# A change to a kernel

A Trainium2 kernel in Tile. Each change is traced through the code before it is run; then its result is given, and at the end why.

## The inputs

From the reference program:

~~~python
D_MODEL = 2048
BATCH = 1
SEQ = 256
DEPTH = 1
HG_HEADS = 16
HG_KDIM = 128
HG_VDIM = 128
HG_WIDTH = HG_HEADS * HG_KDIM
HG_CHUNK = 64
ATTN_GROUPS = ((128, 1), (512, 4), (2048, 16))
ATTN_HEADS_PER_GROUP = 4
HEAD_DIM = 128
ATTN_WIDTH = len(ATTN_GROUPS) * ATTN_HEADS_PER_GROUP * HEAD_DIM
ATTN_OUT = ATTN_HEADS_PER_GROUP * HEAD_DIM
ROPE_THETA = 10000.0
D_FF = 5632
CONV_WIDTH = 3
NORM_EPS = 1e-6
NEG_INF = -1e30
IN_COLS = 4 * HG_WIDTH + 3 * ATTN_WIDTH + 2 * D_MODEL
kernel_name = "hybrid_hgrn2_dilated_attn_convffn"
_drawn_inputs = setup_inputs
def setup_inputs(seed: int = 0) -> dict:
    key = jax.random.key(seed)
    ks = jax.random.split(key, 14)
    nrm = jax.random.normal
    f32 = jnp.float32
    return {
        'x': nrm(ks[0], (BATCH, SEQ, D_MODEL), f32),
        'norm1_g': 1.0 + 0.02 * nrm(ks[1], (DEPTH, D_MODEL), f32),
        'w_in': nrm(ks[2], (DEPTH, D_MODEL, IN_COLS), f32) * D_MODEL ** -0.5,
        'hg_lb_param': 0.5 * nrm(ks[3], (DEPTH + 1, HG_WIDTH), f32),
        'hg_norm_g': 1.0 + 0.02 * nrm(ks[4], (DEPTH, HG_VDIM), f32),
        'w_proj_a': nrm(ks[5], (DEPTH, HG_WIDTH, D_MODEL), f32) * HG_WIDTH ** -0.5,
        'w_proj_b': nrm(ks[6], (DEPTH, ATTN_OUT, D_MODEL), f32) * ATTN_OUT ** -0.5,
        'w_out': nrm(ks[7], (DEPTH, D_MODEL, D_MODEL), f32) * D_MODEL ** -0.5,
        'norm2_g': 1.0 + 0.02 * nrm(ks[8], (DEPTH, D_MODEL), f32),
        'w_up': nrm(ks[9], (DEPTH, D_MODEL, 2 * D_FF), f32) * D_MODEL ** -0.5,
        'conv_w': nrm(ks[10], (DEPTH, CONV_WIDTH, 2 * D_FF), f32) * CONV_WIDTH ** -0.5,
        'conv_b': 0.01 * nrm(ks[11], (DEPTH, 2 * D_FF), f32),
        'w_down': nrm(ks[12], (DEPTH, D_FF, D_MODEL), f32) * D_FF ** -0.5,
        'norm_f_g': 1.0 + 0.02 * nrm(ks[13], (D_MODEL,), f32),
    }
def setup_inputs(seed=0):
    import zlib
    import numpy as np
    out = dict(_drawn_inputs(seed))
    spreads = {}
    factors = {'norm1_g': 4.896,
     'hg_lb_param': 2.831,
     'hg_norm_g': 7.983,
     'norm2_g': 15.652,
     'conv_b': 30.554,
     'norm_f_g': 7.728}
    for name, (base, spread) in spreads.items():
        noise = np.random.default_rng([zlib.crc32(name.encode()), seed]).standard_normal(out[name].shape)
        drawn = base * np.exp(spread * noise) if base else spread * noise
        out[name] = __import__('jax').numpy.asarray(drawn.astype(out[name].dtype))
    for name, factor in factors.items():
        out[name] = (out[name] * factor).astype(out[name].dtype)
    return out
~~~

## The kernel

This version passes the check below.

~~~python
import math
from collections import deque
from contextlib import ExitStack, contextmanager
import numpy as np
import concourse.bass as bass
import concourse.tile as tile
from concourse import mybir
from concourse._compat import with_exitstack
F32 = mybir.dt.float32
F32R = mybir.dt.float32r
U8 = mybir.dt.uint8
AF = mybir.ActivationFunctionType
ALU = mybir.AluOpType
AX = mybir.AxisListType
P = 128
T = 256
D = 2048
KD = D // P
NJ = D // 512
NH = 16
HG = 4
NGRP = NH // HG
C = HG * T
AG = 3
AH = 4
DFF = 5632
NFF = DFF // P
FB = 4
NBLK = NFF // FB
PARTS = ((0, 6), (6, NBLK))
EPS = 1e-6
UNIT = 16
LOOKAHEAD = 2
SIDE_US = 1.8
WARM = 12
START_X = {0: ((2, 4),), 1: ((4, 8),), 2: ((8, 12),), 3: ((12, 16),)}
def stream_spec():
    spec = []
    def stat(name, col, k0, nk):
        for k in range(k0, k0 + nk):
            spec.append((name, k * P, col))
    def mov(name, col, k0, nk):
        for k in range(k0, k0 + nk):
            for c in range(4):
                spec.append((name, k * P, col + c * P))
    o_q, o_f, o_i, o_g = 0, 2048, 4096, 6144
    o_aq, o_ak, o_av, o_ga, o_gb = 8192, 9728, 11264, 12800, 14848
    for k in range(KD):
        for base in (o_av, o_aq):
            for c in range(AH):
                spec.append(("w_in", k * P, base + c * P))
    for h in range(AH):
        stat("w_in", o_ak + h * P, 0, KD)
    for j in range(1, AG):
        for base in (o_aq, o_ak):
            for h in range(AH):
                stat("w_in", base + (j * AH + h) * P, 0, KD)
        mov("w_in", o_av + j * 512, 0, KD)
    for g in range(NGRP):
        for base in (o_f, o_q):
            for h in range(HG):
                stat("w_in", base + (g * HG + h) * P, 0, KD)
        mov("w_in", o_i + g * 512, 0, KD)
        mov("w_in", o_g + g * 512, 0, KD)
    for base in (o_ga, o_gb):
        for j in range(NJ):
            mov("w_in", base + j * 512, 0, KD)
    for j in range(NJ):
        mov("w_proj_b", j * 512, 0, AH)
        mov("w_proj_a", j * 512, 0, KD)
    for j in range(NJ):
        mov("w_out", j * 512, 0, KD)
    for b0, b1 in PARTS:
        for b in range(b0, b1):
            mov("w_up", b * 512, 0, KD)
            mov("w_up", DFF + b * 512, 0, KD)
        for j in range(NJ):
            mov("w_down", j * 512, b0 * FB, (b1 - b0) * FB)
    assert len(spec) % UNIT == 0
    return spec
NUNITS = len(stream_spec()) // UNIT
ORDER = np.concatenate([np.arange(P), np.arange(T - 1, P - 1, -1)])
def block_mask(b):
    p = np.arange(P)[:, None]
    m = np.repeat(np.arange(2), P // 2)[None, :]
    n = np.tile(np.repeat(np.arange(P // (2 * b)), b), 2)[None, :]
    return ((p // (2 * b) == n) & ((p // b) % 2 == m)).astype(np.float32)
LEVELS = (1, 2, 4, 8, 16, 32, 64)
def constants():
    half = P // 2
    inv = np.exp(np.float32(-math.log(10000.0)) * np.arange(half, dtype=np.float32) * np.float32(2.0 / P))
    ang = np.arange(T, dtype=np.float32)[:, None] * inv.astype(np.float32)[None, :]
    cos, sin = np.cos(ang).T, np.sin(ang).T
    rope = np.stack([np.concatenate([cos, cos], 0), np.concatenate([-sin, sin], 0)], 1).astype(np.float32)
    t, s = ORDER[:, None], ORDER[None, :]
    am = []
    for window, dil in ((128, 1), (512, 4), (2048, 16)):
        ok = (t >= s) & ((t - s) % dil == 0) & ((t - s) // dil <= window // dil)
        am.append(np.where(ok, 0.0, -1e30).astype(np.float32))
    levels = [block_mask(b) for b in LEVELS]
    return {
        "c_rope": np.ascontiguousarray(rope[:, :, ORDER]),
        "c_mask0": np.stack([a[:P, :P] for a in am], 1),
        "c_mask1": np.stack([a[P:, :] for a in am], 1),
        "c_level": np.concatenate(levels + [np.eye(P, dtype=np.float32)], 1),
    }
PARAMS = [
    ("g2", KD), ("lb0", NH), ("lb1", NH), ("hn", 1),
    ("cw0", 2 * NFF), ("cw1", 2 * NFF), ("cw2", 2 * NFF), ("cb", 2 * NFF),
]
POFF = {}
_o = 0
for _n, _w in PARAMS:
    POFF[_n] = (_o, _w)
    _o += _w
NPAR = _o
@with_exitstack
def hybrid_block(ctx, tc, x_p, x_t, weights, g1, gf, params, c_rope, c_mask0, c_mask1, c_level, out):
    nc = tc.nc
    vec, act, pe = nc.vector, nc.scalar, nc.tensor
    const = ctx.enter_context(tc.tile_pool(name="const", bufs=1))
    wp = ctx.enter_context(tc.tile_pool(name="wp", bufs=1))
    sb = ctx.enter_context(tc.tile_pool(name="sb", bufs=1))
    psm = ctx.enter_context(tc.tile_pool(name="psm", bufs=4, space=bass.MemoryType.PSUM))
    pss = ctx.enter_context(tc.tile_pool(name="pss", bufs=4, space=bass.MemoryType.PSUM))
    def w4(shape, name, dt=F32):
        n = math.prod(shape)
        t = sb.tile([P, (4096 + 64) // (1 if dt == U8 else 4)], dt, tag="w4", name=name, bufs=28)[:, :n]
        names = "abcd"[: len(shape)]
        return t.rearrange(f"p ({' '.join(names)}) -> p {' '.join(names)}", **dict(zip(names, shape)))
    def w1(name, n=T, dt=F32):
        return sb.tile([P, n], dt, tag="w1", name=name, bufs=12)
    def small(shape, name, tag, bufs=2):
        return sb.tile([P] + list(shape), F32, tag=tag, name=name, bufs=bufs)
    def main_bank(name):
        return psm.tile([P, 512], F32, tag="mm", name=name)
    def side_bank(name):
        return pss.tile([P, 512], F32, tag="sd", name=name)
    g1s = const.tile([P, KD], F32, name="g1s")
    ones = const.tile([P, P], F32, name="ones")
    nc.gpsimd.memset(ones, 1.0)
    eps = const.tile([P, 1], F32, name="eps")
    nc.gpsimd.memset(eps, EPS)
    c15 = const.tile([P, 1], F32, name="c15")
    nc.gpsimd.memset(c15, 1.5)
    par = const.tile([P, NPAR], F32, name="par")
    rope = const.tile([P, 2, T], F32, name="rope")
    ident = const.tile([P, P], F32, name="ident")
    def pc(name, i=0):
        return par[:, POFF[name][0] + i : POFF[name][0] + i + 1]
    raws, splits = {}, {}
    last = [None, None]
    @contextmanager
    def in_turn(*instructions):
        with ExitStack() as stack:
            for i in instructions:
                stack.enter_context(tc.issue_after(i.ins))
            yield
    xt = [w4([4, T], f"xt{q}") for q in range(4)]
    def load_x(k0, k1):
        for q in range(k0 // 4, (k1 - 1) // 4 + 1):
            a, b = max(k0, 4 * q), min(k1, 4 * q + 4)
            nc.sync.dma_start(xt[q][:, a - 4 * q : b - 4 * q, :], x_p[:, a:b, :])
    def load(u):
        if u >= NUNITS or u in raws:
            return
        r = wp.tile([P, UNIT * P], F32, tag="raw", name=f"raw{u}", bufs=3)
        n = (4, 2)[u] if u < 2 else 1
        w = UNIT * P // n
        for q in range(n):
            nc.sync.dma_start(r[:, q * w : (q + 1) * w], weights[u, :, q * w : (q + 1) * w])
        raws[u] = r
        for k0, k1 in START_X.get(u, ()):
            load_x(k0, k1)
        if u == 3:
            nc.sync.dma_start(ident, c_level[:, len(LEVELS) * P :])
            nc.sync.dma_start(rope, c_rope)
            nc.sync.dma_start(par, params)
    xu = [w4([2, 2, T], f"xu{i}", F32R) for i in range(KD // 2)]
    def x_pair(k):
        return xu[k // 2][:, k % 2].rearrange("p a t -> p (a t)")
    def split_x(k):
        src, dst, g = xt[k // 4][:, k % 4], xu[k // 2][:, k % 2], g1s[:, k : k + 1]
        act.activation(dst[:, 0], src, AF.Copy, scale=g)
        vec.scalar_tensor_tensor(dst[:, 1], src, g, dst[:, 0].bitcast(F32), op0=ALU.mult, op1=ALU.subtract)
    def split(u):
        if u >= NUNITS or u in splits:
            return
        load(u)
        parts = []
        half = UNIT * P // 2
        for s in range(2):
            hi = wp.tile([P, half], F32R, tag="hi", name=f"hi{u}_{s}", bufs=4)
            lo = wp.tile([P, half], F32R, tag="lo", name=f"lo{u}_{s}", bufs=4)
            n = 2 if u == 0 else 1
            w = half // n
            for q in range(n):
                raw = raws[u][:, s * half + q * w : s * half + (q + 1) * w]
                if u < KD // 2 and q == 0:
                    split_x(2 * u + s)
                last[0] = act.activation(hi[:, q * w : (q + 1) * w], raw, AF.Copy)
                last[1] = vec.tensor_tensor(lo[:, q * w : (q + 1) * w], raw, hi[:, q * w : (q + 1) * w].bitcast(F32), op=ALU.subtract)
            parts.append((hi, lo))
        splits[u] = parts
    ones_r = const.tile([P, P], F32R, name="ones_r")
    vec.tensor_copy(ones_r, ones)
    warm = side_bank("warm")
    for _ in range(WARM):
        pe.matmul(warm[:, :P], ones, ones, start=True, stop=True)
    pos = [0]
    side = deque()
    debt = [0.0]
    def pump(us):
        debt[0] += us
        while side and debt[0] > 0:
            try:
                debt[0] -= next(side[0])
            except StopIteration:
                side.popleft()
        if not side:
            debt[0] = min(debt[0], 0.0)
    def drain():
        while side:
            for _ in side[0]:
                pass
            side.popleft()
        debt[0] = 0.0
    def next_tiles(n):
        i = pos[0]
        u, r = divmod(i, UNIT)
        if r == 0:
            for v in range(u, u + LOOKAHEAD + 1):
                split(v)
            load(u + LOOKAHEAD + 1)
            pump(SIDE_US)
        h, q = divmod(r, UNIT // 2)
        hi, lo = splits[u][h]
        pos[0] += n
        return hi[:, q * P : (q + n) * P], lo[:, q * P : (q + n) * P]
    def tile_step(ps, pairs, k, nk):
        hi, lo = next_tiles(1)
        pair = pairs(k)
        pe.matmul(ps, hi, pair, start=(k == 0), stop=False, skip_group_check=True)
        pe.matmul(ps[:, T:], lo, pair[:, :T], start=False, stop=(k == nk - 1), skip_group_check=True)
    def stationary(pairs, nk, name):
        ps = main_bank(name)
        for k in range(nk):
            tile_step(ps, pairs, k, nk)
        return ps
    def summed(ps, dst, name):
        t = w1(name)
        act.activation(t, ps[:, T:], AF.Copy)
        vec.tensor_tensor(dst, ps[:, :T], t, op=ALU.add)
    def split_pair(dst, src):
        act.activation(dst[:, 0], src, AF.Copy)
        vec.tensor_tensor(dst[:, 1], src, dst[:, 0].bitcast(F32), op=ALU.subtract)
    def newton_rsqrt(r, v, s):
        act.activation(s, v, AF.Sqrt)
        vec.reciprocal(r, s)
        vec.tensor_tensor(s, r, r, op=ALU.mult)
        vec.scalar_tensor_tensor(s, v, -0.5, s, op0=ALU.mult, op1=ALU.mult)
        vec.scalar_tensor_tensor(r, s, 1.5, r, op0=ALU.add, op1=ALU.mult)
    def rsqrt_rows(ssq, n, r, name):
        ps = side_bank(f"{name}_ps")
        pe.matmul(ps[:, :T], ones, ssq, start=True, stop=True)
        v = w1(f"{name}_v")
        vec.tensor_scalar(v, ps[:, :T], 1.0 / n, EPS, op0=ALU.mult, op1=ALU.add)
        newton_rsqrt(r, v, w1(f"{name}_s"))
    ssq = w1("ssq1")
    rst = const.tile([P, 2], F32, name="rst")
    rstd = const.tile([P, T], F32, name="rstd1")
    def first_norm():
        for q in range(4):
            sq = w4([4, T], f"sq{q}")
            act.activation(sq, xt[q], AF.Square)
            r = w1("ssqp", T) if q else ssq
            vec.tensor_reduce(r, sq.rearrange("p k t -> p t k"), axis=AX.X, op=ALU.add)
            if q:
                vec.tensor_tensor(ssq, ssq, r, op=ALU.add)
            yield 1.7
        rsqrt_rows(ssq, D, rstd, "rstd1")
        yield 4.0
        for i in range(2):
            vec.tensor_tensor(rope[:, i], rope[:, i], rstd, op=ALU.mult)
        ps = side_bank("rt")
        for m in range(2):
            pe.transpose(ps[:, m * P : (m + 1) * P], rstd[:, m * P : (m + 1) * P], ident)
        for m in range(2):
            vec.tensor_copy(rst[:, m : m + 1], ps[:, m * P : m * P + 1])
        with in_turn(*last):
            lower_bounds()
        yield 2.0
    lbm = const.tile([P, NH], F32, name="lbm")
    lbe = const.tile([P, 2, NH], F32, name="lbe")
    lb = const.tile([P, 2, NH], F32, name="lb")
    def lower_bounds():
        l0 = par[:, POFF["lb0"][0] : POFF["lb0"][0] + NH]
        l1 = par[:, POFF["lb1"][0] : POFF["lb1"][0] + NH]
        vec.tensor_tensor(lbm, l0, l1, op=ALU.max)
        vec.tensor_tensor(lbe[:, 0], l0, lbm, op=ALU.subtract)
        vec.tensor_tensor(lbe[:, 1], l1, lbm, op=ALU.subtract)
        act.activation(lbe, lbe, AF.Exp)
        vec.tensor_tensor(lbm, lbe[:, 0], lbe[:, 1], op=ALU.add)
        vec.reciprocal(lbm, lbm)
        vec.tensor_tensor(lb[:, 0], lbe[:, 0], lbm, op=ALU.mult)
        vec.tensor_scalar(lb[:, 1], lb[:, 0], -1.0, 1.0, op0=ALU.mult, op1=ALU.add)
    side.append(first_norm())
    def moving_step(pst, parts, k, k0, nk):
        hi, lo = next_tiles(4)
        for m in range(2):
            xh, xl = parts(k, m)
            pe.matmul(pst[m], xl, hi, start=(k == k0), stop=False)
            pe.matmul(pst[m], xh, hi, start=False, stop=False)
            pe.matmul(pst[m], xh, lo, start=False, stop=(k == k0 + nk - 1))
    def moving(parts, k0, nk, name):
        pst = [main_bank(f"{name}_{m}") for m in range(2)]
        for k in range(k0, k0 + nk):
            moving_step(pst, parts, k, k0, nk)
        return pst
    def x_parts(k, m):
        pair = x_pair(k)
        return pair[:, m * P : (m + 1) * P], pair[:, T + m * P : T + (m + 1) * P]
    def normed(pst, dst):
        for m in range(2):
            act.activation(dst[:, m], pst[m], AF.Copy, scale=rst[:, m : m + 1])
    def sig(pst, dst):
        for m in range(2):
            act.activation(dst[:, m], pst[m], AF.Sigmoid, scale=rst[:, m : m + 1])
    aq, ak, av = [], [], []
    def rope_side(raw, dst, name):
        xs = w4([AH, T], f"xs_{name}")
        nc.gpsimd.dma_start(xs[0:64], raw[64:128])
        nc.gpsimd.dma_start(xs[64:128], raw[0:64])
        cosr = rope[:, 0:1].to_broadcast([P, AH, T])
        sinr = rope[:, 1:2].to_broadcast([P, AH, T])
        vec.tensor_tensor(dst, raw, cosr, op=ALU.mult)
        yield 1.2
        vec.tensor_tensor(xs, xs, sinr, op=ALU.mult)
        yield 1.2
        vec.tensor_tensor(dst, dst, xs, op=ALU.add)
        yield 1.2
    def attention_in(j, nm, banks=None):
        raw = w4([AH, T], f"a{nm}raw{j}")
        for h in range(AH):
            ps = banks[h] if banks else stationary(x_pair, KD, f"a{nm}{j}_{h}")
            summed(ps, raw[:, h], f"a{nm}t{j}_{h}")
        dst = w4([AH, T], f"a{nm}{j}")
        side.append(rope_side(raw, dst, f"{nm}{j}"))
        return dst
    v0 = w4([2, 512], "av0")
    vps = [main_bank(f"avp0_{m}") for m in range(2)]
    qps = [(main_bank if h < 2 else side_bank)(f"aqp0_{h}") for h in range(AH)]
    with tc.manual_schedule(engines={mybir.EngineType.Activation, mybir.EngineType.DVE, mybir.EngineType.SP}):
        load_x(0, 2)
        nc.sync.dma_start(g1s, g1)
        for k in range(KD):
            moving_step(vps, x_parts, k, 0, KD)
            for h in range(AH):
                tile_step(qps[h], x_pair, k, KD)
        drain()
    normed(vps, v0)
    aq.append(attention_in(0, "q", qps))
    ak.append(attention_in(0, "k"))
    av.append(v0)
    for j in range(1, AG):
        aq.append(attention_in(j, "q"))
        ak.append(attention_in(j, "k"))
        v = w4([2, 512], f"av{j}")
        normed(moving(x_parts, 0, KD, f"avp{j}"), v)
        av.append(v)
    mask0, mask1 = w4([AG, P], "mask0"), w4([AG, T], "mask1")
    nc.gpsimd.dma_start(mask0, c_mask0)
    nc.gpsimd.dma_start(mask1, c_mask1)
    ob = [w4([2, 2, T], f"ob{i}", F32R) for i in range(2)]
    scale = float(P) ** -0.5
    def attention_side():
        for h in range(AH):
            pts = []
            for m in range(2):
                w = P * (m + 1)
                sm = w4([AG * w], f"sm{h}_{m}")
                banks = [(0, 3)] if m == 0 else [(0, 2), (2, 3)]
                for lo_j, hi_j in banks:
                    ps = side_bank(f"sc{h}_{m}_{lo_j}")
                    n = (hi_j - lo_j) * w
                    for j in range(lo_j, hi_j):
                        pe.matmul(ps[:, (j - lo_j) * w : (j - lo_j + 1) * w], aq[j][:, h, m * P : (m + 1) * P], ak[j][:, h, :w], start=True, stop=True)
                    vec.tensor_tensor(
                        sm[:, lo_j * w : lo_j * w + n].rearrange("p (g t) -> p g t", t=w),
                        ps[:, :n].rearrange("p (g t) -> p g t", t=w),
                        (mask0, mask1)[m][:, lo_j:hi_j],
                        op=ALU.add,
                    )
                    yield n / 960 + 0.1
                mx = small([1], f"mx{h}_{m}", "mx", 4)
                vec.tensor_reduce(mx, sm, axis=AX.X, op=ALU.max)
                vec.tensor_scalar(mx, mx, -scale, None, op0=ALU.mult)
                z = small([1], f"az{h}_{m}", "az", 4)
                act.activation(sm, sm, AF.Exp, bias=mx, scale=scale, accum_out=z)
                zi = small([1], f"azi{h}_{m}", "azi", 4)
                vec.reciprocal(zi, z)
                yield AG * w / 960 + 0.3
                vec.tensor_scalar(sm, sm, zi, None, op0=ALU.mult)
                yield AG * w / 1920 + 0.1
                pt = w4([AG * (m + 1), P], f"pt{h}_{m}")
                nblk = AG * (m + 1)
                for b0 in range(0, nblk, 3):
                    ps = side_bank(f"tr{h}_{m}_{b0}")
                    for b in range(b0, b0 + 3):
                        pe.transpose(ps[:, (b - b0) * P : (b - b0 + 1) * P], sm[:, b * P : (b + 1) * P], ident)
                    act.activation(pt[:, b0 : b0 + 3].rearrange("p a b -> p (a b)"), ps[:, : 3 * P], AF.Copy)
                yield 0.1
                pts.append(pt)
            po = side_bank(f"po{h}")
            for j in range(AG):
                vj = av[j][:, :, h * P : (h + 1) * P]
                pe.matmul(po[:, 0:P], vj[:, 0], pts[0][:, j], start=(j == 0), stop=(j == AG - 1))
            for j in range(AG):
                vj = av[j][:, :, h * P : (h + 1) * P]
                for sblk in range(2):
                    pe.matmul(po[:, P:T], vj[:, sblk], pts[1][:, 2 * j + sblk], start=(j == 0 and sblk == 0), stop=(j == AG - 1 and sblk == 1))
            t = w1(f"aot{h}")
            act.activation(t, po[:, :T], AF.Copy)
            split_pair(ob[h // 2][:, h % 2], t)
            yield 0.4
    side.append(attention_side())
    NL = len(LEVELS)
    lev = w4([NL, 2, 64], "lev")
    nc.gpsimd.dma_start(lev, c_level[:, : NL * P].rearrange("p (l m t) -> p l m t", l=NL, m=2))
    cu = w4([NL, 2, HG, 64], "cu", U8)
    for li in range(NL):
        with in_turn(last[0]):
            act.activation(cu[:, li], lev[:, li, :, None, :].to_broadcast([P, 2, HG, 64]), AF.Copy)
    ad = w4([2, HG, P], "ad")
    ot = {}
    def pick(t, offset, *dims):
        a = t[:]
        return bass.AP(tensor=a.tensor, offset=a.offset + offset, ap=[list(a.ap[0])] + [list(d) for d in dims])
    M = HG * P
    def earlier(t, b):
        return pick(t, 0, (M + b, 2), (2 * b, M // (2 * b)), (1, b))
    def later(t, b):
        return pick(t, b, (M - b, 2), (2 * b, M // (2 * b)), (1, b))
    def hgrn_side(g, f, k, q, gt, v):
        qp = w4([2, HG, P], f"qp{g}")
        vec.tensor_tensor(qp, q, k, op=ALU.mult)
        yield 1.2
        for m in range(2):
            pr = w4([2, M], f"pr{g}_{m}", F32R)
            qm = qp[:, m].rearrange("p h t -> p (h t)")
            act.activation(pr[:, 0], qm, AF.Copy)
            vec.tensor_tensor(pr[:, 1], qm, pr[:, 0].bitcast(F32), op=ALU.subtract)
            yield 0.6
            ps = side_bank(f"dg{g}_{m}")
            pe.matmul(ps, ones_r, pr[:, 0], start=True, stop=False)
            pe.matmul(ps, ones_r, pr[:, 1], start=False, stop=True)
            vec.tensor_tensor(
                ad[:, m], ident[:, None, :].to_broadcast([P, HG, P]), ps.rearrange("p (h t) -> p h t", h=HG), op=ALU.mult
            )
            yield 0.6
        vec.tensor_tensor(qp, q, f, op=ALU.mult)
        yield 1.2
        tot, nt = f, 2 * M
        for li, b in enumerate(LEVELS):
            ps = side_bank(f"lv{g}_{b}")
            psv = ps.rearrange("p (m h t) -> p m h t", m=2, h=HG)
            ks = sb.tile([P, M], F32, tag="o2", name=f"ks{g}_{b}", bufs=6)
            act.activation(
                ks.rearrange("p (n a b) -> p n a b", a=2, b=b),
                pick(k, 0, (2 * b, M // (2 * b)), (M + b, 2), (1, b)),
                AF.Copy,
            )
            for h in range(HG):
                qs = pick(qp, h * P + b, (M - b, 2), (2 * b, P // (2 * b)), (1, b))
                pe.matmul(psv[:, :, h], ks[:, h * P : (h + 1) * P], qs, start=True, stop=True)
            four_d = "p (m n b) -> p m n b"
            vec.copy_predicated(
                later(ad, b),
                cu[:, li].rearrange("p m h t -> p (m h t)").rearrange(four_d, m=2, b=b),
                ps.rearrange(four_d, m=2, b=b),
            )
            yield 0.6
            half = nt // 2
            te = pick(tot, 0, (half + 1, 2), (2, half // 2), (0, b))
            tl = pick(tot, 1, (half - 1, 2), (2, half // 2), (0, b))
            vec.tensor_tensor(later(qp, b), later(qp, b), te, op=ALU.mult)
            yield 0.6
            vec.tensor_tensor(earlier(k, b), earlier(k, b), tl, op=ALU.mult)
            yield 0.6
            if b < 64:
                new = sb.tile([P, half], F32, tag=f"tot{b}", name=f"tot{g}_{b}", bufs=1)
                vec.tensor_tensor(new, pick(tot, 0, (2, half)), pick(tot, 1, (2, half)), op=ALU.mult)
                tot, nt = new, half
                yield 0.3
        ps = side_bank(f"lv{g}_128")
        for h in range(HG):
            pe.matmul(ps[:, h * P : (h + 1) * P], k[:, 0, h], qp[:, 1, h], start=True, stop=True)
        a01 = sb.tile([P, HG, P], F32, tag="a01", name=f"a01_{g}", bufs=1)
        act.activation(a01.rearrange("p h t -> p (h t)"), ps, AF.Copy)
        yield 0.1
        for m in range(2):
            po = side_bank(f"ho{g}_{m}")
            for h in range(HG):
                dst, cols = po[:, h * P : (h + 1) * P], slice(h * P, (h + 1) * P)
                if m:
                    pe.matmul(dst, a01[:, h], v[:, 0, cols], start=True, stop=False)
                pe.matmul(dst, ad[:, m, h], v[:, m, cols], start=(m == 0), stop=True)
            sq = sb.tile([P, M], F32, tag="o2", name=f"osq{g}_{m}", bufs=6)
            act.activation(sq, po, AF.Square)
            ss = small([HG], f"oss{g}_{m}", "oss")
            vec.tensor_reduce(ss, sq.rearrange("p (h v) -> p h v", h=HG), axis=AX.X, op=ALU.add)
            yield 0.7
            sd = small([HG], f"osd{g}_{m}", "osd")
            act.activation(sd, ss, AF.Sqrt, bias=eps, scale=1.0 / P)
            vec.reciprocal(sd, sd)
            o1 = sb.tile([P, HG, P], F32, tag="o2", name=f"oo{g}_{m}", bufs=6)
            vec.tensor_tensor(
                o1, po.rearrange("p (h v) -> p h v", h=HG), sd[:, :, None].to_broadcast([P, HG, P]), op=ALU.mult
            )
            yield 0.9
            o1 = o1.rearrange("p h v -> p (h v)")
            vec.tensor_tensor(o1, o1, gt[:, m], op=ALU.mult)
            yield 0.7
            pt = side_bank(f"ott{g}_{m}")
            for h in range(HG):
                pe.transpose(pt[:, h * P : (h + 1) * P], o1[:, h * P : (h + 1) * P], ident)
            pt = pt.rearrange("p (h t) -> p h t", h=HG)
            og = w4([HG, 2, P], f"ot{g}_{m}", F32R)
            act.activation(og[:, :, 0], pt, AF.Copy, scale=pc("hn"))
            vec.scalar_tensor_tensor(og[:, :, 1], pt, pc("hn"), og[:, :, 0].bitcast(F32), op0=ALU.mult, op1=ALU.subtract)
            yield 0.7
            ot[g, m] = og
    def halves(a):
        return a.rearrange("p (m t) -> p m t", m=2)
    def four(name, by_half=False):
        t = w4([2, HG, P] if by_half else [HG, T], name)
        for h in range(HG):
            ps = stationary(x_pair, KD, f"{name}p{h}")
            if by_half:
                second = w1(f"{name}t{h}")
                act.activation(second, ps[:, T:], AF.Copy)
                vec.tensor_tensor(t[:, :, h], halves(ps[:, :T]), halves(second), op=ALU.add)
            else:
                summed(ps, t[:, h], f"{name}t{h}")
        if by_half:
            r = halves(rstd)[:, :, None, :].to_broadcast([P, 2, HG, P])
        else:
            r = rstd[:, None, :].to_broadcast([P, HG, T])
        vec.tensor_tensor(t, t, r, op=ALU.mult)
        return t
    def silu(t, name):
        s = w4(list(t.shape[1:]), name)
        act.activation(s, t, AF.Sigmoid)
        vec.tensor_tensor(t, t, s, op=ALU.mult)
    for g in range(NGRP):
        z = four(f"z{g}", True)
        f = w4([2, HG, P], f"f{g}")
        act.activation(f, z, AF.Sigmoid)
        act.activation(z, z, AF.Sigmoid, scale=-1.0)
        for h in range(HG):
            i = g * HG + h
            vec.tensor_scalar(f[:, :, h], f[:, :, h], lb[:, 1, i : i + 1], lb[:, 0, i : i + 1], op0=ALU.mult, op1=ALU.add)
            vec.tensor_scalar(z[:, :, h], z[:, :, h], lb[:, 1, i : i + 1], None, op0=ALU.mult)
        q = four(f"q{g}", True)
        silu(q, f"qs{g}")
        v = w4([2, 512], f"v{g}")
        normed(moving(x_parts, 0, KD, f"vp{g}"), v)
        gt = w4([2, 512], f"g{g}")
        pst = moving(x_parts, 0, KD, f"gp{g}")
        sig(pst, gt)
        for m in range(2):
            vec.scalar_tensor_tensor(gt[:, m], pst[m], rst[:, m : m + 1], gt[:, m], op0=ALU.mult, op1=ALU.mult)
        side.append(hgrn_side(g, f, z, q, gt, v))
    eg = []
    for n in range(2):
        for j in range(NJ):
            t = w4([2, 512], f"eg{n}_{j}")
            sig(moving(x_parts, 0, KD, f"egp{n}_{j}"), t)
            eg.append(t)
    drain()
    def ob_parts(k, m):
        pair = ob[k // 2][:, k % 2].rearrange("p a t -> p (a t)")
        return pair[:, m * P : (m + 1) * P], pair[:, T + m * P : T + (m + 1) * P]
    def ot_parts(k, m):
        og = ot[k // HG, m]
        return og[:, k % HG, 0], og[:, k % HG, 1]
    mixed = [[w4([4, 2, P], f"mix{j}_{m}", F32R) for m in range(2)] for j in range(NJ)]
    def mix_parts(k, m):
        t = mixed[k // 4][m]
        return t[:, k % 4, 0], t[:, k % 4, 1]
    def stage(name):
        return sb.tile([P, 512], F32, tag="o2", name=name, bufs=6)
    for j in range(NJ):
        psb = moving(ob_parts, 0, AH, f"yb{j}")
        ybs = []
        for m in range(2):
            yb = stage(f"ybs{j}_{m}")
            vec.tensor_tensor(yb, psb[m], eg[NJ + j][:, m], op=ALU.mult)
            ybs.append(yb)
        psa = moving(ot_parts, 0, KD, f"ya{j}")
        for m in range(2):
            ya = stage(f"yas{j}_{m}")
            vec.tensor_tensor(ya, psa[m], eg[j][:, m], op=ALU.mult)
            vec.tensor_tensor(ya, ya, ybs[m], op=ALU.add)
            pt = side_bank(f"mixt{j}_{m}")
            for c in range(4):
                pe.transpose(pt[:, c * P : (c + 1) * P], ya[:, c * P : (c + 1) * P], ident)
            pt = pt.rearrange("p (c t) -> p c t", c=4)
            hi, lo = (
                pick(mixed[j][m], a * P + (P - 1 if m else 0), (2 * P, 4), (-1 if m else 1, P)) for a in range(2)
            )
            act.activation(hi, pt, AF.Copy)
            vec.tensor_tensor(lo, pt, hi.bitcast(F32), op=ALU.subtract)
    ht = []
    for j in range(NJ):
        t = w4([2, 512], f"h{j}")
        act.dma_start(t, x_t[:, j])
        ht.append(t)
    hv = [w4([2, 2, T], f"hv{i}", F32R) for i in range(KD // 2)]
    def hv_parts(k, m):
        t = hv[k // 2][:, k % 2]
        return t[:, 0, m * P : (m + 1) * P], t[:, 1, m * P : (m + 1) * P]
    def square_sums(name):
        return const.tile([P, 2, NJ], F32, name=name)
    def square_sum(dst, j, m, name):
        act.activation(stage(name), ht[j][:, m], AF.Square, accum_out=dst[:, m, j : j + 1])
    def rsqrt_tokens(sums, name):
        v, r, s = (const.tile([P, 2], F32, name=f"{name}_{n}") for n in "vrs")
        vec.tensor_reduce(v, sums, axis=AX.X, op=ALU.add)
        vec.tensor_scalar(v, v, 1.0 / D, EPS, op0=ALU.mult, op1=ALU.add)
        newton_rsqrt(r, v, s)
        return r
    ss2 = square_sums("ss2")
    for j in range(NJ):
        pst = moving(mix_parts, 0, KD, f"wo{j}")
        h = ht[j]
        for m in range(2):
            vec.tensor_tensor(h[:, m], h[:, m], pst[m], op=ALU.add)
        for i in range(2):
            pt = side_bank(f"ht{j}_{i}").rearrange("p (c t) -> p c t", c=2)
            for c in range(2):
                for m in range(2):
                    n = (2 * i + c) * P
                    pe.transpose(pt[:, c, m * P : (m + 1) * P], h[:, m, n : n + P], ident)
            for c in range(2):
                k = 4 * j + 2 * i + c
                d = hv[k // 2][:, k % 2]
                act.activation(d[:, 0], pt[:, c], AF.Copy, scale=pc("g2", k))
                vec.scalar_tensor_tensor(d[:, 1], pt[:, c], pc("g2", k), d[:, 0].bitcast(F32), op0=ALU.mult, op1=ALU.subtract)
        for m in range(2):
            square_sum(ss2, j, m, f"sq2_{j}_{m}")
    rstd2 = rsqrt_tokens(ss2, "rstd2")
    def up(b, c0, name):
        pst = moving(hv_parts, 0, KD, name)
        ups = []
        for m in range(2):
            u = stage(f"{name}u{m}")
            act.activation(u, pst[m], AF.Copy, scale=rstd2[:, m : m + 1])
            ups.append(u)
        t = w4([FB, T], f"{name}c")
        for i in range(2):
            pt = side_bank(f"{name}t{i}").rearrange("p (c t) -> p c t", c=2)
            for c in range(2):
                for m in range(2):
                    n = (2 * i + c) * P
                    pe.transpose(pt[:, c, m * P : (m + 1) * P], ups[m][:, n : n + P], ident)
            for c in range(2):
                d, s, col = t[:, 2 * i + c], pt[:, c], c0 + 2 * i + c
                act.activation(d, s, AF.Identity, bias=pc("cb", col), scale=pc("cw2", col))
                vec.scalar_tensor_tensor(d[:, 1:], s[:, : T - 1], pc("cw1", col), d[:, 1:], op0=ALU.mult, op1=ALU.add)
                vec.scalar_tensor_tensor(d[:, 2:], s[:, : T - 2], pc("cw0", col), d[:, 2:], op0=ALU.mult, op1=ALU.add)
        return t
    ss3 = square_sums("ss3")
    for part, (b0, b1) in enumerate(PARTS):
        ff = [w4([2, 2, T], f"ff{part}_{i}", F32R) for i in range((b1 - b0) * FB // 2)]
        for b in range(b0, b1):
            a = up(b, b * FB, f"ua{b}")
            gelu = act.activation(a, a, AF.Gelu_apprx_tanh)
            if b == NBLK - 1:
                with in_turn(gelu):
                    act.activation(small([1], "tab", "tab", 1), eps, AF.Sqrt)
            g = up(b, NFF + b * FB, f"ub{b}")
            vec.tensor_tensor(g, a, g, op=ALU.mult)
            for i in range(2):
                d, s = ff[(b - b0) * 2 + i], g[:, 2 * i : 2 * i + 2]
                act.activation(d[:, :, 0], s, AF.Copy)
                vec.tensor_tensor(d[:, :, 1], s, d[:, :, 0].bitcast(F32), op=ALU.subtract)
        if part:
            gfb = [w4([2, 512], f"gfb{i}") for i in range(2)]
            for i in range(2):
                nc.gpsimd.dma_start(gfb[i].rearrange("p a n -> p (a n)"), gf[:, i * 1024 : (i + 1) * 1024].to_broadcast([P, 1024]))
        def ff_parts(k, m, ff=ff, k0=b0 * FB):
            t = ff[(k - k0) // 2][:, (k - k0) % 2]
            return t[:, 0, m * P : (m + 1) * P], t[:, 1, m * P : (m + 1) * P]
        for j in range(NJ):
            pst = moving(ff_parts, b0 * FB, (b1 - b0) * FB, f"dn{part}_{j}")
            for m in range(2):
                h = ht[j][:, m]
                vec.tensor_tensor(h, h, pst[m], op=ALU.add)
                if part:
                    square_sum(ss3, j, m, f"sq3_{j}_{m}")
                    vec.tensor_tensor(h, h, gfb[j // 2][:, j % 2], op=ALU.mult)
    rstd3 = rsqrt_tokens(ss3, "rstd3")
    for j in range(NJ):
        for m in range(2):
            h = ht[j][:, m]
            if (2 * j + m) % 3 == 2:
                act.activation(h, h, AF.Copy, scale=rstd3[:, m : m + 1])
            else:
                vec.tensor_scalar(h, h, rstd3[:, m : m + 1], None, op0=ALU.mult)
            (nc.sync if m else act).dma_start(out[:, j, m], h)
def kernel(**inputs):
    import concourse.bacc as _bacc
    from concourse.bass_utils import run_bass_kernel_spmd as _run
    a = {k: np.asarray(v) for k, v in inputs.items()}
    mats = {n: a[n][0] for n in ("w_in", "w_proj_a", "w_proj_b", "w_out", "w_up", "w_down")}
    spec = stream_spec()
    w = np.empty((NUNITS, P, UNIT, P), np.float32)
    for i, (name, r, c) in enumerate(spec):
        w[i // UNIT, :, i % UNIT, :] = mats[name][r : r + P, c : c + P]
    def cols(v):
        return np.asarray(v).reshape(-1, P).T
    par = np.empty((P, NPAR), np.float32)
    values = {
        "g2": cols(a["norm2_g"][0]),
        "lb0": cols(a["hg_lb_param"][0]), "lb1": cols(a["hg_lb_param"][1]), "hn": cols(a["hg_norm_g"][0]),
        "cw0": cols(a["conv_w"][0, 0]), "cw1": cols(a["conv_w"][0, 1]), "cw2": cols(a["conv_w"][0, 2]),
        "cb": cols(a["conv_b"][0]),
    }
    for n, (o, wd) in POFF.items():
        par[:, o : o + wd] = values[n]
    def tokens_last(x):
        return np.ascontiguousarray(x.T.reshape(KD, P, T).transpose(1, 0, 2))
    arrays = {
        "x_p": tokens_last(a["x"][0][ORDER]),
        "x_t": np.ascontiguousarray(a["x"][0].reshape(2, P, NJ, 512).transpose(1, 2, 0, 3)),
        "weights": w.reshape(NUNITS, P, UNIT * P),
        "g1": cols(a["norm1_g"][0]),
        "gf": np.ascontiguousarray(a["norm_f_g"][None]),
        "params": par,
        **constants(),
    }
    nc = _bacc.Bacc("TRN2", target_bir_lowering=False, num_devices=1)
    args = [nc.dram_tensor(n, v.shape, mybir.dt.from_np(v.dtype), kind="ExternalInput").ap() for n, v in arrays.items()]
    args.append(nc.dram_tensor("y", (P, NJ, 2, 512), F32, kind="ExternalOutput").ap())
    with tile.TileContext(nc) as tc:
        hybrid_block(tc, *args)
    r = _run(nc, [arrays], core_ids=[0])
    y = r.results[0]["y"]
    return np.ascontiguousarray(y.transpose(2, 0, 1, 3).reshape(T, D))[None]
~~~

## The check

Each version is built for the chip and then run in the instruction-level simulator with its race detector on. The run must end, and the outputs must be finite and agree with the reference within bounds. A version can fail by a data race, a semaphore race, a deadlock, NaN or inf, wrong values, a read of memory that it has not written, or a refusal by the build. The simulator fills memory that was never written with NaN and refuses most reads of bytes that still belong to an earlier tile. Tile gives a tile its slot at its first write; tiles of one tag take their slots in the order in which the code first writes them, while other ready work may be reordered; a deadlock over slots is found when the kernel is built. The race detector takes semaphore waits and drains, with what follows from them, as order. Queue order serves between TensorE's matmuls and transposes, except in the row-tile case below; on another engine it does not order a compute instruction's write after an earlier compute instruction's read, whatever the distance. It also counts as data races, when nothing orders them, two engines on one PSUM bank and 32-partition quadrant, reads included; two matmuls from different row tiles of one tiling mode into one bank and quadrant; and two Pool instructions in which different Q7 cores both read or both write the same 16 partitions, the cores being counted from each operand's start partition. A wait on an engine's compute instruction covers its earlier compute instructions. Most reads of SBUF or PSUM bytes last written under another tensor's name are refused, padding included.

## Change 1, to the kernel above

~~~diff
--- before.py
+++ after.py
@@ -79,6 +79,9 @@
     assert len(spec) % UNIT == 0
     return spec
 NUNITS = len(stream_spec()) // UNIT
+def is_moving(spec, u):
+    (_, r0, c0), (_, r1, c1) = spec[u * UNIT : u * UNIT + 2]
+    return r0 == r1 and u >= KD
 ORDER = np.concatenate([np.arange(P), np.arange(T - 1, P - 1, -1)])
 def block_mask(b):
     p = np.arange(P)[:, None]
@@ -176,13 +179,24 @@
             nc.sync.dma_start(ident, c_level[:, len(LEVELS) * P :])
             nc.sync.dma_start(rope, c_rope)
             nc.sync.dma_start(par, params)
+    def pick(t, offset, *dims):
+        a = t[:]
+        return bass.AP(tensor=a.tensor, offset=a.offset + offset, ap=[list(a.ap[0])] + [list(d) for d in dims])
+    ORDERS = ((512, 256, 128, 1), (512, 1, 256, 2), (512, 1, 2, 4), (4, 1, 2, 8))
+    def values(t, i, order, a, m=None):
+        si, sa, sm, st = ORDERS[order % 4]
+        dims = [(sa, 2)] * (a is None) + [(sm, 2)] * (m is None) + [(st, P)]
+        return pick(t, si * i + sa * (a or 0) + sm * (m or 0), *dims)
+    def by_half(t):
+        return t.rearrange("p (m t) -> p m t", m=2)
     xu = [w4([2, 2, T], f"xu{i}", F32R) for i in range(KD // 2)]
-    def x_pair(k):
-        return xu[k // 2][:, k % 2].rearrange("p a t -> p (a t)")
+    def x_values(k, a, m=None):
+        return values(xu[k // 2], k % 2, k // 4, a, m)
     def split_x(k):
-        src, dst, g = xt[k // 4][:, k % 4], xu[k // 2][:, k % 2], g1s[:, k : k + 1]
-        act.activation(dst[:, 0], src, AF.Copy, scale=g)
-        vec.scalar_tensor_tensor(dst[:, 1], src, g, dst[:, 0].bitcast(F32), op0=ALU.mult, op1=ALU.subtract)
+        src, g = by_half(xt[k // 4][:, k % 4]), g1s[:, k : k + 1]
+        hi, lo = x_values(k, 0), x_values(k, 1)
+        act.activation(hi, src, AF.Copy, scale=g)
+        vec.scalar_tensor_tensor(lo, src, g, hi.bitcast(F32), op0=ALU.mult, op1=ALU.subtract)
     def split(u):
         if u >= NUNITS or u in splits:
             return
@@ -236,16 +250,18 @@
         h, q = divmod(r, UNIT // 2)
         hi, lo = splits[u][h]
         pos[0] += n
-        return hi[:, q * P : (q + n) * P], lo[:, q * P : (q + n) * P]
-    def tile_step(ps, pairs, k, nk):
+        parts = hi[:, q * P : (q + n) * P], lo[:, q * P : (q + n) * P]
+        if n == 4 and h and u >= KD:
+            return [pick(t, 0, (16, 16), (256, 2), (1, 16)) for t in parts]
+        return parts
+    def tile_step(ps, k, nk):
         hi, lo = next_tiles(1)
-        pair = pairs(k)
-        pe.matmul(ps, hi, pair, start=(k == 0), stop=False, skip_group_check=True)
-        pe.matmul(ps[:, T:], lo, pair[:, :T], start=False, stop=(k == nk - 1), skip_group_check=True)
-    def stationary(pairs, nk, name):
+        pe.matmul(ps, hi, x_values(k, None), start=(k == 0), stop=False, skip_group_check=True)
+        pe.matmul(ps[:, T:], lo, x_values(k, 0), start=False, stop=(k == nk - 1), skip_group_check=True)
+    def stationary(nk, name):
         ps = main_bank(name)
         for k in range(nk):
-            tile_step(ps, pairs, k, nk)
+            tile_step(ps, k, nk)
         return ps
     def summed(ps, dst, name):
         t = w1(name)
@@ -318,8 +334,7 @@
             moving_step(pst, parts, k, k0, nk)
         return pst
     def x_parts(k, m):
-        pair = x_pair(k)
-        return pair[:, m * P : (m + 1) * P], pair[:, T + m * P : T + (m + 1) * P]
+        return x_values(k, 0, m), x_values(k, 1, m)
     def normed(pst, dst):
         for m in range(2):
             act.activation(dst[:, m], pst[m], AF.Copy, scale=rst[:, m : m + 1])
@@ -342,7 +357,7 @@
     def attention_in(j, nm, banks=None):
         raw = w4([AH, T], f"a{nm}raw{j}")
         for h in range(AH):
-            ps = banks[h] if banks else stationary(x_pair, KD, f"a{nm}{j}_{h}")
+            ps = banks[h] if banks else stationary(KD, f"a{nm}{j}_{h}")
             summed(ps, raw[:, h], f"a{nm}t{j}_{h}")
         dst = w4([AH, T], f"a{nm}{j}")
         side.append(rope_side(raw, dst, f"{nm}{j}"))
@@ -356,7 +371,7 @@
         for k in range(KD):
             moving_step(vps, x_parts, k, 0, KD)
             for h in range(AH):
-                tile_step(qps[h], x_pair, k, KD)
+                tile_step(qps[h], k, KD)
         drain()
     normed(vps, v0)
     aq.append(attention_in(0, "q", qps))
@@ -433,9 +448,6 @@
             act.activation(cu[:, li], lev[:, li, :, None, :].to_broadcast([P, 2, HG, 64]), AF.Copy)
     ad = w4([2, HG, P], "ad")
     ot = {}
-    def pick(t, offset, *dims):
-        a = t[:]
-        return bass.AP(tensor=a.tensor, offset=a.offset + offset, ap=[list(a.ap[0])] + [list(d) for d in dims])
     M = HG * P
     def earlier(t, b):
         return pick(t, 0, (M + b, 2), (2 * b, M // (2 * b)), (1, b))
@@ -535,7 +547,7 @@
     def four(name, by_half=False):
         t = w4([2, HG, P] if by_half else [HG, T], name)
         for h in range(HG):
-            ps = stationary(x_pair, KD, f"{name}p{h}")
+            ps = stationary(KD, f"{name}p{h}")
             if by_half:
                 second = w1(f"{name}t{h}")
                 act.activation(second, ps[:, T:], AF.Copy)
@@ -618,8 +630,7 @@
         ht.append(t)
     hv = [w4([2, 2, T], f"hv{i}", F32R) for i in range(KD // 2)]
     def hv_parts(k, m):
-        t = hv[k // 2][:, k % 2]
-        return t[:, 0, m * P : (m + 1) * P], t[:, 1, m * P : (m + 1) * P]
+        return tuple(values(hv[k // 2], k % 2, k // 4, a, m) for a in range(2))
     def square_sums(name):
         return const.tile([P, 2, NJ], F32, name=name)
     def square_sum(dst, j, m, name):
@@ -644,9 +655,9 @@
                     pe.transpose(pt[:, c, m * P : (m + 1) * P], h[:, m, n : n + P], ident)
             for c in range(2):
                 k = 4 * j + 2 * i + c
-                d = hv[k // 2][:, k % 2]
-                act.activation(d[:, 0], pt[:, c], AF.Copy, scale=pc("g2", k))
-                vec.scalar_tensor_tensor(d[:, 1], pt[:, c], pc("g2", k), d[:, 0].bitcast(F32), op0=ALU.mult, op1=ALU.subtract)
+                s, (hi, lo) = by_half(pt[:, c]), (values(hv[k // 2], k % 2, k // 4, a) for a in range(2))
+                act.activation(hi, s, AF.Copy, scale=pc("g2", k))
+                vec.scalar_tensor_tensor(lo, s, pc("g2", k), hi.bitcast(F32), op0=ALU.mult, op1=ALU.subtract)
         for m in range(2):
             square_sum(ss2, j, m, f"sq2_{j}_{m}")
     rstd2 = rsqrt_tokens(ss2, "rstd2")
@@ -682,16 +693,17 @@
             g = up(b, NFF + b * FB, f"ub{b}")
             vec.tensor_tensor(g, a, g, op=ALU.mult)
             for i in range(2):
-                d, s = ff[(b - b0) * 2 + i], g[:, 2 * i : 2 * i + 2]
-                act.activation(d[:, :, 0], s, AF.Copy)
-                vec.tensor_tensor(d[:, :, 1], s, d[:, :, 0].bitcast(F32), op=ALU.subtract)
+                for c in range(2):
+                    s = by_half(g[:, 2 * i + c])
+                    hi, lo = (values(ff[(b - b0) * 2 + i], c, b - b0, a) for a in range(2))
+                    act.activation(hi, s, AF.Copy)
+                    vec.tensor_tensor(lo, s, hi.bitcast(F32), op=ALU.subtract)
         if part:
             gfb = [w4([2, 512], f"gfb{i}") for i in range(2)]
             for i in range(2):
                 nc.gpsimd.dma_start(gfb[i].rearrange("p a n -> p (a n)"), gf[:, i * 1024 : (i + 1) * 1024].to_broadcast([P, 1024]))
         def ff_parts(k, m, ff=ff, k0=b0 * FB):
-            t = ff[(k - k0) // 2][:, (k - k0) % 2]
-            return t[:, 0, m * P : (m + 1) * P], t[:, 1, m * P : (m + 1) * P]
+            return tuple(values(ff[(k - k0) // 2], (k - k0) % 2, (k - k0) // 4, a, m) for a in range(2))
         for j in range(NJ):
             pst = moving(ff_parts, b0 * FB, (b1 - b0) * FB, f"dn{part}_{j}")
             for m in range(2):
@@ -718,6 +730,10 @@
     w = np.empty((NUNITS, P, UNIT, P), np.float32)
     for i, (name, r, c) in enumerate(spec):
         w[i // UNIT, :, i % UNIT, :] = mats[name][r : r + P, c : c + P]
+    for u in range(NUNITS):
+        if is_moving(spec, u):
+            d = w[u].reshape(P, 4, 4 * P)[:, 2:]
+            d[:] = d.reshape(P, 2, 16, 2, 16).transpose(0, 1, 3, 2, 4).reshape(P, 2, 4 * P)
     def cols(v):
         return np.asarray(v).reshape(-1, P).T
     par = np.empty((P, NPAR), np.float32)
~~~

### Trace

1. The diff, hunk by hunk.
   - `is_moving(spec, u)`: a host test on the first two entries of a unit.
   - `pick` moves up. `ORDERS`, `values` and `by_half` are new. `x_pair` becomes `x_values`, and `split_x` writes `xu` (tag w4, 1024 words used) through it.
   - `next_tiles` may return a three-dimensional view of `hi`/`lo` (tags hi and lo, 1024 words each).
   - `tile_step` and `stationary` lose `pairs`. `x_parts`, `attention_in`, the first loop and `four` follow.
   - `hv_parts` and the writes of `hv`, and `ff_parts` and the writes of `ff`, use `values`. One ACT/DVE pair over two c becomes two pairs.
   - The host permutes part of `w`.
   - No pool, tag, bank, semaphore or bufs count changes.

2. Is each `ORDERS` layout a bijection over the tile's 1024 words? The offset is si·i + sa·a + sm·m + st·t.
   - Order 0: 512i+256a+128m+t, the old layout.
   - Order 1: 512i+a+256m+2t. Here 2t+a covers 0..255, m adds 256 and i adds 512.
   - Order 2: 512i+a+2m+4t, where 4·127+3 = 511.
   - Order 3: 4i+a+2m+8t, where 8·127+4+3 = 1023.

   All four cover 0..1023 once each. Every word of a tile is therefore written, and none is written twice.

3. Do the writer and reader of `xu` agree? `split_x(k)` writes `x_values(k, 0)` and `x_values(k, 1)`. Both go to `values(xu[k // 2], k % 2, k // 4, a, m)`, and `tile_step` and `x_parts` call the same function.
   - k=0: tile 0, i=0, order 0.
   - k=7: tile 3, i=1, order 1.
   - k=15: tile 7, i=1, order 3.

   Could two k of one tile have different orders? 2n and 2n+1 share k//4, so no. With `a=0`, `a is None` is false and `a or 0` is 0; `m=0` behaves likewise.

4. Shapes in `split_x`: `hi` is [P,2,128] with steps (sm, st). The source `by_half(xt[..][:, k % 4])` is also [P,2,128] with t = 128m+t. `hi.bitcast(F32)` on a `pick` result is the form that the `mixed` code uses. ACT and DVE get two free dimensions in SBUF, which is legal there.

5. `tile_step`: the moving operand is `x_values(k, None)`, dims (sa,2),(sm,2),(st,128). These run in the order a, m, t, so column a·256+m·128+t of `ps` gets the old value. `ps` is [P,512] and the operand [P,2,2,128]. Is a shape mismatch refused? The passing line `pe.matmul(psv[:, :, h], ks[...], qs)` has output [P,2,128] and `qs` [P,2,128/(2b),b], so equal counts suffice. Three free dimensions match `qs` too. The second matmul has [P,2,128] into `ps[:, T:]`, 256 against 256. Start and stop flags are untouched.

6. Stationary operands: `x_values(k, 0, m)` is [P,128] with step 1, 2, 4 or 8 words. The partition step is `a.ap[0]`, one row, as dim 0 must be. The Trainium skill's TensorE page gives fast weight load a column step range up to 1,024 elements, so a stepped stationary operand is a known form. For F32R in particular the Trainium skill does not say. The starts are whole words, hence aligned.

7. The host permutation: `w[u].reshape(P, 4, 512)[:, 2:]` is a view of groups 2 and 3 (entries 8..15). Splitting column n = 32c+16b+e and transposing to (b,c,e) stores it at 256b+16c+e. The final reshape cannot merge strides 16 and 32, so it copies before `d[:] =` writes back; source and destination do not alias. The kernel reads (16,16),(256,2),(1,16), that is 16c+256b+e, in order c, b, e, which is natural order. For n=37 (c=1, b=0, e=5), stored 21 and read 21. For n=511, stored 256+240+15 = 511 and read 511.

8. Offset of that view: `t` is `hi[:, q * P : (q + 4) * P]`. With h=1, r is 8 or 12, so q is 0 or 4 and the offset is 0 or 512. The largest reach is 512+511 = 1023, inside the tile. `pick` adds `a.offset`, so the slice's start is kept. `splits[u][1]` holds entries 8..15, the two permuted groups.

9. Do the host and kernel conditions select the same units? The first phase uses 16·8/16 = 8 units, 0..7: `r0 == r1`, but u<16 on both sides. `ak` 0 takes 8..11, `aq` 1 takes 12..15 and `ak` 1 takes 16..19; all are stationary, with rows 0 and 128 differing and n=1. `av` 1 takes 20..23, the first moving units past KD. No moving unit falls in 8..15.

   Later lengths are 64 entries per `mov` over KD, 16 for w_proj_b, and 24·4 = 96 and 20·4 = 80 for w_down. All are multiples of 16, so no unit mixes kinds. Every moving unit starts with rows r,r and is consumed with n=4. Both tests agree.

10. Moving operand for `moving_step`: [P,16,2,16] against `pst[m]` [P,512], count 512 and three free dimensions, like step 5. `hi, lo = next_tiles(4)` unpacks the two-element list.

11. `hv`: written with i=k%2 and order k//4 for k=4j+2i+c, and read by `hv_parts` the same way. `s, (hi, lo)` unpacks a generator at once, so its `k` is current. Each source is [P,2,128] of one PSUM bank, already fp32.

12. `ff`: written to index 2(b−b0)+i with inner c and order b−b0. With k−k0 = 4(b−b0)+2i+c the reader has //2 = 2(b−b0)+i, %2 = c and //4 = b−b0. Part 0's last block has b−b0 = 5, `5 % 4` = 1 on both sides. The g slice 2i+c is the same column block as before.

13. Does interleaving `hi` and `lo` open a race? DVE writes `lo` while reading `hi`, so it waits for ACT's write. In order 3, ACT's `hi` of the odd k lies between DVE's `lo` words of the even k. The bytes are disjoint, and a coarser range tracker would add only a program-order wait. Such waits point backwards, and `split(u)` traces both k of a tile before any matmul reads them, so the manual schedule gains no cycle. `ff` had hi/lo alternate within one tile before.

14. Names: `four` has a parameter `by_half` that hides the function, but its body calls `halves`. `kernel` has its own `values` dict. `pick` precedes every use and keeps its body. No `x_pair` call remains. First writes of `xu`, `hv` and `ff` keep their tile order, so slot order is unchanged.

15. Weighing: arithmetic, coverage, unit selection and dependencies all close. The riskiest new access is the F32R moving view (16,16),(256,2),(1,16), whose values are closed by the matching `transpose(0, 1, 3, 2, 4)` and whose form resembles `qs`. What remains is an unseen operand rule for stepped F32R. The forecast is a pass.

Verdict before the run: it passes the check (chance of passing: 88 in 100).

### Result

The version passed the check. It also gave the right result on a Trainium2 chip.

## Why change 1 passed

A near version was refused by the build:

~~~text
AssertionError: matmul: the stationary operand (lhsT) lowers to [[1040, 128], [-1, 128]], whose free dimension has a negative step; the compiler back end reads the stationary operand back to front, so lhsT cannot be reversed (the compiler back end: "RHS AP cannot have negative stride")
  line 769, in kernel: hybrid_block(tc, *args)
  line 378, in hybrid_block: moving_step(vps, x_parts, k, 0, KD)
  line 334, in moving_step: pe.matmul(pst[m], xl, hi, start=(k == k0), stop=False)
~~~

From that version to this one (the hunks that bear on the fault; 4 others are left out):

~~~diff
--- before.py
+++ after.py
@@ -183,9 +183,9 @@
         a = t[:]
         return bass.AP(tensor=a.tensor, offset=a.offset + offset, ap=[list(a.ap[0])] + [list(d) for d in dims])
-    ORDERS = ((256, 128, 1, 0), (1, 256, 2, 0), (1, 2, 4, 0), (256, 128, -1, P - 1))
+    ORDERS = ((512, 256, 128, 1), (512, 1, 256, 2), (512, 1, 2, 4), (4, 1, 2, 8))
     def values(t, i, order, a, m=None):
-        sa, sm, st, o = ORDERS[order % 4]
+        si, sa, sm, st = ORDERS[order % 4]
         dims = [(sa, 2)] * (a is None) + [(sm, 2)] * (m is None) + [(st, P)]
-        return pick(t, 512 * i + sa * (a or 0) + sm * (m or 0) + o, *dims)
+        return pick(t, si * i + sa * (a or 0) + sm * (m or 0), *dims)
     def by_half(t):
         return t.rearrange("p (m t) -> p m t", m=2)
~~~

The easiest place to break was the stationary operand. `x_parts` hands `pe.matmul` a `pick` view whose free dimension has step st from `ORDERS`.

In the near version the last entry was `(256, 128, -1, P - 1)`. `moving_step` passes `xl` as lhsT first. With `order` equal to k // 4, the likely first refusal is k = 12. The message prints `[[1040, 128], [-1, 128]]`: one tile row of (4096 + 64) / 4 = 1040 words, then step -1. The rule comes from the message: the compiler back end reads the stationary operand back to front, so lhsT may not be reversed.

Here `ORDERS` ends in `(4, 1, 2, 8)`, and st is 1, 2, 4 or 8, so every stationary view steps forward. The `+ o` start offset is gone too. The new si carries i, and 4i + a + 2m + 8t covers 0 to 1023 once, so the values survive.

The Trainium skill's TensorE page gives fast weight load, which is not for FP32, a column step range from -1,023 to 1,024. Its negative half does not help an lhsT that this build refuses.

The trace in hindsight. The forecast was right. Steps 2, 3 and 6 decided it: complete layouts, one function for writer and reader, and forward stationary steps. Step 6 listed steps of 1, 2, 4 or 8 words but did not ask about sign, the rule that the near version broke.

Step 5 is false in one number: "has output [P,2,128]". `psv` splits 512 columns into m = 2, h = 4 and t = 64, so `psv[:, :, h]` is [P,2,64]. Its 128 elements still equal the count of `qs`, so the conclusion stands.

The result settles the doubt of steps 6 and 15: stepped F32R operands build, and the chip gave the right result.

To carry over. When a change gives a matmul's stationary operand a new access pattern, check the sign of its free step as well as that writer and reader share one complete layout; a reversed lhsT is refused at build.
